# Block of spatial gating, state-space scan and product-key expert lookup

A Trainium2 kernel in Tile, and a series of changes to it. Each change is traced through the code, then its result is given.

The kernel handles 1024 tokens as three groups of 2, 3 and 3 blocks of 128; `front` runs the gated mixing, the state-space scan, the output projection and the expert key scores of one group. The operands of each `mm3` product are split into high and low parts by `A` and `V`, and `mm3` adds three of the four partial products in PSUM. Scan state, `yacc`, `x1_d` and the key scores pass between stages through `dram` tiles, while `raw`, `whi`, `wlo`, `mt` and `row` tiles rotate through a fixed number of slots each. Two groups fetch expert rows with indirect loads on `POOL`, and the last group computes all experts densely. Expert work is interleaved with later `front` code, and waits derived from each tile's accesses order engines, DMAs and slot reuse.

## The inputs

The reference program's inputs, by name, type and shape:

~~~text
x: float32 [1, 1024, 1024]
p: float32 [1, 1, 1024, 256]
w_in: float32 [1, 1024, 10272]
b_gate: float32 [1, 2048]
gm_ln_g: float32 [1, 1024]
gm_ln_b: float32 [1, 1024]
gm_w_s: float32 [1, 8, 128, 128]
gm_b_s: float32 [1, 8, 128]
gm_w_out: float32 [1, 1024, 1024]
ssd_conv_w: float32 [1, 4, 4096]
ssd_conv_b: float32 [1, 4096]
ssd_dt_bias: float32 [1, 32]
ssd_a_log: float32 [1, 32]
ssd_d: float32 [1, 32]
ssd_norm_w: float32 [1, 2048]
ssd_w_out: float32 [1, 2048, 1024]
w_o: float32 [1, 1024, 1024]
ln1_g: float32 [1, 1024]
ln1_b: float32 [1, 1024]
peer_w_q: float32 [1, 1024, 2048]
peer_k1: float32 [1, 8, 128, 128]
peer_k2: float32 [1, 8, 128, 128]
peer_u: float32 [1, 16384, 1024]
peer_v: float32 [1, 16384, 1024]
ple_w_proj: float32 [1, 256, 1024]
ple_w_gate: float32 [1, 1024, 1024]
ple_b_gate: float32 [1, 1024]
ln2_g: float32 [1, 1024]
ln2_b: float32 [1, 1024]
~~~

## The kernel

This version passes the check below. Parts that the changes do not touch are left out, as marked.

~~~python
import math
from contextlib import ExitStack
import concourse.bass as bass
import concourse.tile as tile
from concourse import mybir
from concourse._compat import with_exitstack
F32 = mybir.dt.float32
F32R = mybir.dt.float32r
I32 = mybir.dt.int32
U32 = mybir.dt.uint32
BF16 = mybir.dt.bfloat16
AF = mybir.ActivationFunctionType
OP = mybir.AluOpType
PSUM = bass.MemoryType.PSUM
DRAM = bass.MemoryType.DRAM
D = 1024
S = 1024
KD = D // 128
GROUPS = [(2, "gather"), (3, "gather"), (3, "dense")]
NG = len(GROUPS)
I2B = 8
TC, GI = 32, 4
AHEAD = (22, 20, 6)
NCOL = 32
HEADS = 8
TOPK = 16
OFF = [sum(TOPK // (a + 1) for a in range(n)) for n in range(TOPK + 1)]
PAIRS = HEADS * TOPK
O1_ACT = 1
LAG = 6
QLAG = 4
TOGETHER = 2000
NOSYNC = mybir.DependencyInfo(mybir.DependencyClass.NoSync, mybir.DependencyReason.DATA)
RING = 12
PARTS = 2
VDVE = (0, 0, 0, 0)
BESIDE = 3
CST = 300
AHEAD_W = (150, 20)
AHEAD_G, AHEAD_E = 300, 60
LEAD = 50
UNIT = 5.35
SIDE = (0.82, 0.78, 0.80, 0.66, 0.78)
ALPHA = 2 ** 0.25
EPS = 1e-5
def chain(gens):
    for g in gens:
        yield from g
def take(g, n):
    for _ in range(n):
        yield next(g)
def merge(*gens):
    done = [[0.0, i, g, n] for i, (g, n) in enumerate(gens)]
    while done:
        d = min(done)
        c = next(d[2], None)
        if c is None:
            done.remove(d)
        else:
            d[0] += c / d[3]
            yield c if d[1] < 2 else 0.0
def rows(ap, off, n, parts=128, stride=0):
    return bass.AP(tensor=ap.tensor, offset=ap.offset + off, ap=[[stride, parts], [1, n]])
@with_exitstack
def block_kernel(ctx, tc, a, out):
    nc = tc.nc
    V, A, PE, DMA, POOL = nc.vector, nc.scalar, nc.tensor, nc.sync, nc.gpsimd
    cst = ctx.enter_context(tc.tile_pool(name="cst", bufs=1))
    dram = ctx.enter_context(tc.tile_pool(name="dram", bufs=1, space=DRAM))
    ring = ctx.enter_context(tc.tile_pool(name="ring", bufs=RING))
    peer = ctx.enter_context(tc.tile_pool(name="peer", bufs=1))
    wp = ctx.enter_context(tc.tile_pool(name="wp", bufs=2))
    psv = ctx.enter_context(tc.tile_pool(name="psv", bufs=1, space=PSUM))
    ident = cst.tile([128, 128], F32, name="ident")
    tri = cst.tile([128, 128], F32, name="tri")
    ones = cst.tile([128, 128], F32, name="ones")
    iota16 = cst.tile([128, TOPK], BF16, name="iota16")
    off16 = cst.tile([128, TOPK], BF16, name="off16")
    doff16 = cst.tile([128, TOPK], BF16, name="doff16")
# ... lines 80 to 82 left out
    eps = cst.tile([128, 1], F32, name="eps")
# ... lines 84 to 91 left out
    def load(name, shape, src=None):
        t = cst.tile(shape, F32, name="c_" + name)
        DMA.dma_start(t, a[name] if src is None else src)
        return t
    hist = cst.tile([128, 32, 3], F32, name="hist")
    with tc.high_priority(offset=-CST):
# ... lines 98 to 106 left out
        nega = cst.tile([128, NCOL], F32, name="nega")
# ... lines 108 to 110 left out
    def split(hi, lo, src):
        A.copy(hi, src)
        V.tensor_sub(lo, src, hi.bitcast(F32))
    def weights(src, k, n):
        raw = wp.tile([128, k, n], F32, name="raw", tag="raw", bufs=4)
        hi = wp.tile([128, k, n], F32R, name="whi", tag="whi", bufs=3)
        lo = wp.tile([128, k, n], F32R, name="wlo", tag="wlo", bufs=3)
        with tc.high_priority(offset=AHEAD_W[0]):
            DMA.dma_start(raw, src)
        with tc.high_priority(offset=AHEAD_W[1]):
            A.copy(hi, raw)
            V.tensor_sub(lo, raw, hi.bitcast(F32))
        return hi, lo
    def mm3(p, lhs, rhs, start, stop, skip=False):
        (lh, ll), (rh, rl) = lhs, rhs
        PE.matmul(p, lhsT=lh, rhs=rh, start=start, stop=False, skip_group_check=skip)
        PE.matmul(p, lhsT=lh, rhs=rl, start=False, stop=False, skip_group_check=skip)
        PE.matmul(p, lhsT=ll, rhs=rh, start=False, stop=stop, skip_group_check=skip)
    def channel_major(src, xh, xl):
        hi, lo = weights(src, KD, 128)
        p = ps["mm"].tile([128, xh.shape[2]], F32, name="mm")
        for k in range(KD):
            mm3(p, (hi[:, k], lo[:, k]), (xh[:, k], xl[:, k]), k == 0, k == KD - 1)
        return p
    def token_major(src, xh, xl, nk=KD):
        nb = xh.shape[2] // 128
        pp = [ps["mm"].tile([128, min(2, nb - c), 256], F32, name="mm") for c in range(0, nb, 2)]
        for kk in range(0, nk, 4):
            n = min(4, nk)
            hi, lo = weights(src[kk // 4], n, 256)
            for c in range(nb):
                for k in range(n):
                    t = slice(c * 128, c * 128 + 128)
                    mm3(pp[c // 2][:, c % 2, :], (xh[:, kk + k, t], xl[:, kk + k, t]),
                        (hi[:, k], lo[:, k]), kk + k == 0 and c % 2 == 0, kk + k == nk - 1, True)
        return [(slice(2 * i, 2 * i + p.shape[1]), p) for i, p in enumerate(pp)]
    def rstd_of(var, n, pool):
        sd = pool.tile([128, n], F32, name="sd", tag="sd", bufs=2)
        A.activation(sd, var, AF.Sqrt, bias=eps)
        V.reciprocal(sd, sd)
        return sd
    def normalize(x, st, pool):
        mv = pool.tile([128, 2], F32, name="mv", tag="mv", bufs=2)
        V.bn_aggr(mv, st)
        rs = rstd_of(mv[:, 1:2], 1, pool)
        nm = pool.tile([128, 1], F32, name="nm", tag="nm", bufs=2)
        V.scalar_tensor_tensor(nm, mv[:, 0:1], -1.0, rs, op0=OP.mult, op1=OP.mult)
        A.activation(x, x, AF.Identity, scale=rs, bias=nm)
# ... lines 159 to 161 left out
    def prepare(gi):
        T = GROUPS[gi][0] * 128
# ... lines 164 to 166 left out
        xp = es.enter_context(tc.tile_pool(name="xp", bufs=1, side=where))
        xh = xp.tile([128, KD, T], F32R, name="xh")
        xl = xp.tile([128, KD, T], F32R, name="xl")
        with tc.tile_pool(name="xr", bufs=4, side=where) as xr:
            for k in range(KD):
                raw = xr.tile([128, T], F32, name="xraw")
# ... lines 173 to 175 left out
    def front(gi):
        NB, mode = GROUPS[gi]
        T = NB * 128
# ... lines 179 to 185 left out
        psm = ps["mm"] = ps_es[0].enter_context(tc.tile_pool(name="psm", bufs=4, space=PSUM))
        pst = ps["mt"] = ps_es[0].enter_context(tc.tile_pool(name="pst", bufs=2, space=PSUM))
        phase[0] = 0
        tk_es = ExitStack()
        if selects:
            tk_[0] = tk_es.enter_context(tc.tile_pool(name="tk", bufs=1, side=other))
        previous = chain(list(selects))
        selects.clear()
        def beside(n=BESIDE):
            for _ in range(n):
                next(previous, None)
        with tc.tile_pool(name="ga", bufs=1, side=side_) as ga, \
                tc.tile_pool(name="gb", bufs=2, side=side_) as gb:
            wst = ga.tile([128, 8, 128], F32, name="wst")
            DMA.dma_start(wst, a["wst"])
            add = ga.tile([128, 8, 128], F32, name="add")
            DMA.dma_start(add, rows(a["gmbs"], 0, 1024))
            V.tensor_mul(wst, wst, tri[:, None, :].to_broadcast([128, 8, 128]))
            v = ga.tile([128, NB, 1024], F32, name="v")
            st = ga.tile([128, NB, 4, 6], F32, name="st")
# ... lines 206 to 212 left out
            with tc.tile_pool(name="sd", bufs=1, side=side_) as sd:
                raw = wp.tile([128, KD, NCOL], F32, name="raw", tag="raw", bufs=4)
                DMA.dma_start(raw, a["w_dt"])
                dh = wp.tile([128, KD, NCOL], F32R, name="whi", tag="whi", bufs=3)
                dl = wp.tile([128, KD, NCOL], F32R, name="wlo", tag="wlo", bufs=3)
                split(dh, dl, raw)
                pw = psm.tile([NCOL, T], F32, name="mm")
                for k in range(KD):
                    mm3(pw, (dh[:, k], dl[:, k]), (xh[:, k], xl[:, k]), k == 0, k == KD - 1)
                dtw = gb.tile([NCOL, T], F32, name="dtw", tag="t1", bufs=3)
                A.copy(dtw, pw)
                pd = pst.tile([128, NB, NCOL], F32, name="mt", tag="mt")
# ... lines 225 to 227 left out
                dt = xp.tile(sh, F32, name="dt")
                V.tensor_add(dt, pd, dtb[:, None, :].to_broadcast(sh))
                e = sd.tile(sh, F32, name="e")
                A.activation(e, dt, AF.Abs)
                A.activation(e, e, AF.Exp, scale=-1.0)
                r = sd.tile(sh, F32, name="r")
# ... lines 234 to 237 left out
                q = sd.tile(sh, F32, name="q")
# ... lines 239 to 242 left out
                V.scalar_tensor_tensor(dt, dt, 0.0, q, op0=OP.max, op1=OP.add)
                V.tensor_mul(e, dt, nega[:, None, :].to_broadcast(sh))
                pc = pst.tile([128, 2, NB * NCOL], F32, name="mt", tag="mt")
                dtaf = e.rearrange("p c h -> p (c h)")
                PE.matmul(pc[:, 0, :], lhsT=tri, rhs=dtaf, start=True, stop=True)
                PE.matmul(pc[:, 1, :], lhsT=ones, rhs=dtaf, start=True, stop=True)
                acs = xp.tile(sh, F32, name="acs")
                acsf = acs.rearrange("p c h -> p (c h)")
                A.copy(acsf, pc[:, 0, :])
                cdec = xp.tile(sh, F32, name="cdec")
                A.activation(cdec.rearrange("p c h -> p (c h)"), pc[:, 1, :], AF.Exp)
                dtd = xp.tile(sh, F32, name="dtd")
# ... lines 255 to 258 left out
                pt = pst.tile([NB * NCOL, 128], F32, name="mt", tag="mt")
                PE.transpose(pt, acsf, ident)
                act = sd.tile([NB * NCOL, 128], F32, name="q")
                A.copy(act, pt)
                arow = dram.tile([NCOL, NB, 128], F32, name=f"arow{gi}")
                for c in range(NB):
                    A.dma_start(arow[:, c, :], act[c * NCOL:(c + 1) * NCOL, :])
            for c in range(NB):
                normalize(v[:, c], st[:, c], gb)
            for g4 in range(0, 8, 4):
                pr = pst.tile([128, 4, 128], F32, name="mt", tag="mt")
                PE.matmul(pr.rearrange("p g t -> p (g t)"), lhsT=ones,
                          rhs=wst[:, g4:g4 + 4].rearrange("p g t -> p (g t)"), start=True, stop=True)
                for g in range(g4, g4 + 4):
                    V.scalar_tensor_tensor(add[:, g], pr[:, g - g4], gmb[:, g:g + 1], add[:, g],
                                           op0=OP.mult, op1=OP.add)
            gh = ga.tile([128, 8, T], F32R, name="gh")
            gl = ga.tile([128, 8, T], F32R, name="gl")
            for g in range(8):
                p = channel_major(a["w_u"][g], xh, xl)
                ug = gb.tile([128, T], F32, name="ug", tag="t1", bufs=3)
                A.activation(ug, p, AF.Gelu_apprx_tanh)
                pm = pst.tile([128, NB, 128], F32, name="mt", tag="mt")
                for c in range(NB):
                    PE.matmul(pm[:, c, :], lhsT=v[:, c, g * 128:g * 128 + 128], rhs=wst[:, g, :],
                              start=True, stop=True)
                mix = gb.tile([128, NB, 128], F32, name="mix")
# ... lines 286 to 293 left out
            m0, late = [], []
            for j in range(8):
                pg = channel_major(a["w_g"][j], xh, xl)
                sg = gb.tile([128, T], F32, name="sg", tag="t1", bufs=3)
                A.activation(sg, pg, AF.Sigmoid, bias=bgate[:, j:j + 1])
                if late:
                    A.dma_start(*late.pop())
                py = channel_major(a["gm_w_out"][j], gh, gl)
                V.tensor_mul(sg, sg, py)
                m0.append(dram.tile([128, T], F32, name=f"m0_{gi}_{j}"))
                late.append((m0[j], sg))
                beside()
                yield 2 * unit
            A.dma_start(*late.pop())
# ... lines 308 to 310 left out
        phase[0] = 1
        yacc = []
        sc = ExitStack()
        yp = sc.enter_context(tc.tile_pool(name="yp", bufs=1, side=side_))
        yfh = yp.tile([128, 8, T], F32R, name="yfh")
        yfl = yp.tile([128, 8, T], F32R, name="yfl")
        rrow = yp.tile([128, T], F32, name="rrow")
        with tc.tile_pool(name="sa", bufs=1, side=side_) as sa, tc.tile_pool(name="sb", bufs=2, side=side_) as sb:
            def conv(p, u, name):
                xin = sb.tile([128, T + 3], F32, name="xin")
                if gi > 0:
                    V.tensor_copy(xin[:, :3], hist[:, u, :])
                else:
                    V.memset(xin[:, :3], 0.0)
                A.copy(xin[:, 3:], p)
                if gi < NG - 1:
                    V.tensor_copy(hist[:, u, :], xin[:, T:])
                xc = sb.tile([128, T], F32, name=name, bufs=1 if name == "bT" else 2)
                A.activation(xc, xin[:, 3:], AF.Identity, bias=convb[:, u:u + 1], scale=convw[:, u, 3:4])
                for s in (1, 2, 3):
                    V.scalar_tensor_tensor(xc, xin[:, 3 - s:T + 3 - s], convw[:, u, 3 - s:4 - s], xc,
                                           op0=OP.mult, op1=OP.add)
                A.activation(xc, xc, AF.Silu)
                return xc
            bT, cT, xs, zs, arows, btok, cbm, pvs = [{} for _ in range(8)]
            def make_bc(g):
                bT[g] = conv(channel_major(a["w_xbc"][16 + g], xh, xl), 16 + g, "bT")
                yield unit
                cT[g] = conv(channel_major(a["w_xbc"][24 + g], xh, xl), 24 + g, "cT")
                yield unit
            def make_x(j):
                arows[j] = sb.tile([128, 2, T], F32, name="arow_t")
                DMA.dma_start(arows[j], bass.AP(tensor=arow.tensor, offset=arow.offset + 2 * j * T,
                                                ap=[[0, 128], [T, 2], [1, T]]))
                if gi > 0:
                    pvs[j] = sb.tile([128, 2, 64], F32, name="p0")
                    DMA.dma_start(pvs[j], state_d[gi - 1, j])
                xs[j] = conv(channel_major(a["w_xbc"][j], xh, xl), j, "xs")
                yield unit
                zp = channel_major(a["w_z"][j], xh, xl)
                zs[j] = sb.tile([128, T], F32, name="zs")
                A.activation(zs[j], zp, AF.Silu)
                yield unit
            def core_g(g):
                pb = pst.tile([128, NB, 128], F32, name="mt", tag="mt")
                for c in range(NB):
                    PE.transpose(pb[:, c, :], bT[g][:, c * 128:c * 128 + 128], ident)
                btok[g] = sa.tile([128, NB, 128], F32, name="btok")
                A.copy(btok[g], pb)
                pcb = pst.tile([128, NB, 128], F32, name="mt", tag="mt")
                for c in range(NB):
                    t = slice(c * 128, c * 128 + 128)
                    PE.matmul(pcb[:, c, :], lhsT=bT[g][:, t], rhs=cT[g][:, t], start=True, stop=True)
                cbm[g] = sa.tile([128, NB, 128], F32, name="cbm")
                V.tensor_mul(cbm[g], pcb, tri[:, None, :].to_broadcast([128, NB, 128]))
            def core(j):
                g = j // 2
                arow_t = arows.pop(j)
                hs = slice(2 * j, 2 * j + 2)
                dec = sa.tile([128, 2, NB, 128], F32, name="dec")
# ... lines 371 to 375 left out
                ce = sa.tile([128, 2, T], F32, name="ce")
                A.activation(ce, arow_t, AF.Exp)
                px = pst.tile([128, NB, 2, 64], F32, name="mt", tag="mt")
                for c in range(NB):
                    PE.transpose(px[:, c].rearrange("p h d -> p (h d)"), xs[j][:, c * 128:c * 128 + 128], ident)
                xdt = sa.tile([128, NB, 2, 64], F32, name="xdt")
                xdd = sa.tile([128, NB, 2, 64], F32, name="xdd")
                for o, sc_ in ((xdd, dtd), (xdt, dt)):
                    V.tensor_mul(o, px, sc_[:, :, hs].unsqueeze(3).to_broadcast([128, NB, 2, 64]))
                pst_ = pst.tile([128, NB, 2, 64], F32, name="mt", tag="mt")
                for c in range(NB):
                    PE.matmul(pst_[:, c].rearrange("p h d -> p (h d)"), lhsT=btok[g][:, c, :],
                              rhs=xdd[:, c].rearrange("p h d -> p (h d)"), start=True, stop=True)
                pv = sa.tile([128, NB, 2, 64], F32, name="pv")
                p0 = pvs.pop(j, None)
                for c in range(NB if gi < NG - 1 else NB - 1):
                    if c + gi == 0:
                        A.copy(pv[:, 1], pst_[:, 0])
                        continue
                    for h in range(2):
                        V.scalar_tensor_tensor(pv[:, (c + 1) % NB, h], (pv[:, c] if c else p0)[:, h],
                                               cdec[:, c, 2 * j + h:2 * j + h + 1], pst_[:, c, h],
                                               op0=OP.mult, op1=OP.add)
                if gi < NG - 1:
                    state_d[gi, j] = dram.tile([128, 2, 64], F32, name=f"state_{gi}_{j}")
                V.tensor_mul(dec, dec, cbm[g].unsqueeze(1).to_broadcast([128, 2, NB, 128]))
                V.tensor_mul(ce, ce, cT[g].unsqueeze(1).to_broadcast([128, 2, T]))
                yield 0.2 * unit
                py = pst.tile([128, NB, 128], F32, name="mt", tag="mt")
                for c in range(NB):
                    for h in range(2):
                        o = py[h * 64:h * 64 + 64, c, :]
                        PE.matmul(o, lhsT=xdt[:, c, h, :], rhs=dec[:, h, c, :], start=True, stop=(c + gi == 0),
                                  tile_position=(0, h * 64))
                        if c + gi > 0:
                            PE.matmul(o, lhsT=(pv[:, c] if c else p0)[:, h, :], rhs=ce[:, h, c * 128:c * 128 + 128],
                                      start=False, stop=True, tile_position=(0, h * 64))
                y = sa.tile([128, T], F32, name="y")
                V.scalar_tensor_tensor(y, xs.pop(j), dcol[:, j:j + 1], py.rearrange("p c t -> p (c t)"),
                                       op0=OP.mult, op1=OP.add)
                V.tensor_mul(y, y, zs.pop(j))
                sq = rrow if j == 0 else sa.tile([128, T], F32, name="sq")
                A.activation(sq, y, AF.Square)
                if gi < NG - 1:
                    A.dma_start(state_d[gi, j], pv[:, 0])
# ... lines 421 to 427 left out
            def first_half():
                for j in range(8):
                    p = channel_major(a["ssd_w_out"][j, 0], yfh, yfl)
                    o = sb.tile([128, T], F32, name="yo")
                    A.copy(o, p)
                    yacc.append(dram.tile([128, T], F32, name=f"yacc_{gi}_{j}"))
                    A.dma_start(yacc[j], o)
                    yield unit
# ... lines 436 to 447 left out
            ss = psm.tile([128, T], F32, name="mm")
            PE.matmul(ss, lhsT=ones, rhs=rrow, start=True, stop=True)
            A.activation(rrow, ss, AF.Sqrt, bias=eps, scale=1.0 / 2048)
            V.reciprocal(rrow, rrow)
        mp_es = ExitStack()
        mp = mp_es.enter_context(tc.tile_pool(name="mp", bufs=1, side=other))
        mh = mp.tile([128, 8, T], F32R, name="mh")
        ml = mp.tile([128, 8, T], F32R, name="ml")
        with tc.tile_pool(name="mb", bufs=2, side=side_) as mb:
            for j in range(8):
                ya = mb.tile([128, T], F32, name="ya")
                m0t = mb.tile([128, T], F32, name="m0t")
# ... lines 460 to 462 left out
                sg = mb.tile([128, T], F32, name="sg")
# ... lines 464 to 474 left out
        q0 = q0_es.enter_context(tc.tile_pool(name="q0", bufs=1, side=side_))
        x1 = q0.tile([128, NB, 1024], F32, name="x1")
        st = q0.tile([128, NB, 4, 6], F32, name="st")
        for c in range(NB):
            DMA.dma_start(x1[:, c], a["x"][t0 + c * 128:t0 + c * 128 + 128, :])
        plb = q0.tile([128, 1024], F32, name="plb")
        qa_es = ExitStack()
        lq = qa_es.enter_context(tc.tile_pool(name="lq", bufs=1, side=side_))
        lg = lq.tile([128, 1024], F32, name="lg")
        lb = lq.tile([128, 1024], F32, name="lb")
        pT = lq.tile([128, 2, T], F32, name="pT")
        DMA.dma_start(pT, a["pT"][:, :, t0:t0 + T])
        DMA.dma_start(lg, rows(a["ln1_g"], 0, 1024))
        DMA.dma_start(lb, rows(a["ln1_b"], 0, 1024))
        DMA.dma_start(plb, rows(a["ple_b_gate"], 0, 1024))
        ph = lq.tile([128, 2, T], F32R, name="ph")
        pl = lq.tile([128, 2, T], F32R, name="pl")
        for u in range(4):
            for cc, p in token_major(a["w_o"][u], mh, ml):
                s = x1[:, cc, u * 256:u * 256 + 256]
                V.scalar_tensor_tensor(s, s, ALPHA, p, op0=OP.mult, op1=OP.add)
            for c in range(NB):
                V.bn_stats(st[:, c, u, :], x1[:, c, u * 256:u * 256 + 256])
            if u == 1:
                split(ph, pl, pT)
            yield 2 * unit
        mp_es.close()
        proj = q0.tile([128, NB, 1024], F32, name="proj")
        with tc.tile_pool(name="qa", bufs=1, side=side_) as qa, tc.tile_pool(name="qb", bufs=2, side=side_) as qb:
            for c in range(NB):
                mv = qb.tile([128, 2], F32, name="mv")
                V.bn_aggr(mv, st[:, c])
                rs = rstd_of(mv[:, 1:2], 1, qb)
                V.scalar_tensor_tensor(x1[:, c], x1[:, c], mv[:, 0:1], lg, op0=OP.subtract, op1=OP.mult)
                V.scalar_tensor_tensor(x1[:, c], x1[:, c], rs, lb, op0=OP.mult, op1=OP.add)
            for u in range(4):
                for cc, p in token_major([a["ple_w_proj"][u]], ph, pl, 2):
                    A.copy(proj[:, cc, u * 256:u * 256 + 256], p)
                yield 0.5 * unit
            if mode == "gather":
                for c in range(NB):
                    x1_d[gi, c] = dram.tile([128, 1024], F32, name=f"x1_{gi}_{c}")
                    A.dma_start(x1_d[gi, c], x1[:, c])
            for c in range(NB):
                for k4 in range(2):
                    pt = pst.tile([128, 4, 128], F32, name="mt", tag="mt")
                    for k in range(4):
                        kk = 4 * k4 + k
                        PE.transpose(pt[:, k, :], x1[:, c, kk * 128:kk * 128 + 128], ident)
                    sl = (slice(None), slice(4 * k4, 4 * k4 + 4), slice(c * 128, c * 128 + 128))
                    split(xh[sl], xl[sl], pt)
            vi = qa.tile([128, NB, 2, 16, TOPK], F32, name="vi")
            for u in range(16):
                p = channel_major(a["w_q"][u], xh, xl)
                if u % 2 == 0:
                    k2 = qb.tile([128, 2, 128], F32, name="kT")
                    with tc.high_priority(offset=AHEAD_W[0]):
                        DMA.dma_start(k2, a["kT"][:, u:u + 2, :])
                kT = k2[:, u % 2]
                qT = qb.tile([128, T], F32, name="qT")
                A.copy(qT, p)
                pk = pst.tile([128, NB, 128], F32, name="mt", tag="mt")
                for c in range(NB):
                    PE.matmul(pk[:, c, :], lhsT=qT[:, c * 128:c * 128 + 128], rhs=kT,
                              start=True, stop=True)
                sk = qb.tile([128, NB, 128], F32, name="sk")
                A.copy(sk, pk)
                for c in range(NB):
                    top16(sk[:, c, :], vi[:, c, 0, u, :], vi[:, c, 1, u, :].bitcast(U32), qb, 128)
                yield 1.16 * unit
            for c in range(NB):
                vi_d[gi, c] = dram.tile([128, 2, 16, TOPK], F32, name=f"vi_{gi}_{c}")
                DMA.dma_start(vi_d[gi, c], vi[:, c])
        qa_es.close()
        if mode == "gather":
            with tc.tile_pool(name="pb", bufs=2, side=side_) as qb:
                prepare(gi + 1)
                yield from ple(gi, NB, x1, proj, xh, xl, plb, qb)
            q0_es.close()
            es.close()
# ... lines 555 to 557 left out
        ahp = ah_es.enter_context(tc.tile_pool(name="ahp", bufs=2, side="right"))
        tk_[0] = tk_es.enter_context(tc.tile_pool(name="tk", bufs=1, side="right"))
        ahead = dense_scores(gi, xh, xl, ahp)
        with tc.tile_pool(name="pb", bufs=2) as qb:
# ... lines 562 to 574 left out
    def ple(gi, NB, x1, proj, xh, xl, plb, qb):
        base_d[gi] = dram.tile([NB, 128, 1024], F32, name=f"base_{gi}")
        for u in range(4):
            cs = slice(u * 256, u * 256 + 256)
            sg = qb.tile([128, NB, 256], F32, name="psg")
            for cc, p in token_major(a["ple_w_gate"][u], xh, xl):
                V.tensor_add(sg[:, cc], p, plb[:, None, cs].to_broadcast([128, p.shape[1], 256]))
            A.activation(sg, sg, AF.Sigmoid)
            V.tensor_mul(sg, sg, proj[:, :, cs])
            V.scalar_tensor_tensor(sg, x1[:, :, cs], ALPHA, sg, op0=OP.mult, op1=OP.add)
            DMA.dma_start(base_d[gi][:, :, cs].rearrange("c p n -> p c n"), sg)
            yield 2 * UNIT * NB / 4
    def top16(src, val, ind, pool, n):
        rest = pool.tile([128, n], F32, name="rest", tag="rest")
        V.max(val[:, 0:8], src)
        V.max_index(ind[:, 0:8], val[:, 0:8], src)
        V.match_replace(rest, val[:, 0:8], src, -3.0e38)
        V.max(val[:, 8:16], rest)
        V.max_index(ind[:, 8:16], val[:, 8:16], rest)
    def select(gi, c):
        mode, tk = GROUPS[gi][1], tk_[0]
        vi = tk.tile([128, 2, 16, TOPK], F32, name="vit")
        DMA.dma_start(vi, vi_d[gi, c])
        best = tk.tile([128, HEADS, TOPK], F32, name="best")
        pos = tk.tile([128, HEADS, TOPK], U32, name="pos")
        vv = vi[:, 0].rearrange("p (h s) k -> p h s k", s=2)
        cand = tk.tile([128, HEADS, OFF[TOPK]], F32, name="cand")
# ... lines 602 to 614 left out
        ib = tk.tile([128, 16, TOPK], BF16, name="ib")
        V.tensor_copy(ib, vi[:, 1].bitcast(U32))
        ii = ib.rearrange("p (h s) k -> p h s k", s=2)
        d1 = tk.tile([128, HEADS, TOPK], BF16, name="d1")
        V.tensor_copy(d1[:, :, 0:1], ii[:, :, 0, 0:1])
        V.tensor_sub(d1[:, :, 1:], ii[:, :, 0, 1:], ii[:, :, 0, :TOPK - 1])
        pf = tk.tile([128, HEADS, TOPK], BF16, name="pf")
# ... lines 622 to 624 left out
        cmp = tk.tile(sh, BF16, name="cmp")
        tmp = tk.tile(sh, BF16, name="tmp")
        wide = tk.tile([128, H2, TOPK, 4], F32, name="wide")
        ob = tk.tile([128, H2, TOPK], BF16, name="ob")
        sel = [tk.tile([128, HEADS, TOPK], F32, name=f"sel{n}") for n in range(2)]
        def total(out):
            V.tensor_add(tmp[:, :, :, :8], tmp[:, :, :, :8], tmp[:, :, :, 8:])
            V.tensor_add(wide, tmp[:, :, :, :4], tmp[:, :, :, 4:8])
            V.tensor_add(wide[:, :, :, :2], wide[:, :, :, :2], wide[:, :, :, 2:])
            V.tensor_add(out, wide[:, :, :, 0], wide[:, :, :, 1])
# ... lines 635 to 652 left out
        pr = tk.tile([128, HEADS, TOPK], F32, name="pr")
        V.tensor_sub(pr, best, best[:, :, 0:1].to_broadcast(sh3))
        A.activation(pr, pr, AF.Exp)
        sm = tk.tile([128, HEADS, 1], F32, name="sm")
# ... lines 657 to 660 left out
        pt = ps["mt"].tile([128, 512], F32, name="mt", tag="mt")
        if mode == "gather":
            idx_t[gi, c] = peer.tile([128, PAIRS], I32, name=f"idx{gi}_{c}")
            idxT_t[gi, c] = peer.tile([128, PAIRS], I32, name=f"idxT{gi}_{c}")
            ixT = idxT_t[gi, c].rearrange("p (n q r) -> p n q r", n=PARTS, q=4)
            for p in range(PARTS):
                part = slice(p * PP, p * PP + PP)
                ixf = tk.tile([128, PARTS, PP], F32, name="ixf")
# ... lines 669 to 672 left out
            gate_t[gi, c] = peer.tile([128, PAIRS], F32, name=f"gate{gi}_{c}")
            A.copy(gate_t[gi, c], prf)
        else:
            for n, q in enumerate((sel[0], sel[1], prf)):
                PE.transpose(pt[:, n * 128:n * 128 + 128], q, ident)
            sT = tk.tile([128, 3, 128], F32, name="sT")
            A.copy(sT, pt[:, :384].rearrange("p (n t) -> p n t", n=3))
            sel_t[gi, c] = dram.tile([128, 3, 128], F32, name=f"sel_{gi}_{c}")
            DMA.dma_start(sel_t[gi, c], sT)
        yield 3.0
    def finish_base(src):
        t = peer.tile([128, 1024], F32, name="x1b", tag="x1b", bufs=2)
        POOL.dma_start(t, src)
        return t
    def finish_loads():
        ts = [ring.tile([128, 1024], F32, name="row", tag="row") for _ in range(2)]
        for t, n in zip(ts, ("ln2_g", "ln2_b")):
            POOL.dma_start(t, rows(a[n], 0, 1024))
        return ts
    def finish(acc, psum, g, b, r0, pool):
        if psum is not None:
            V.tensor_add(acc, acc, psum)
        st = pool.tile([128, 2, 6], F32, name="st")
        for h in range(2):
            V.bn_stats(st[:, h, :], acc[:, h * 512:h * 512 + 512])
        normalize(acc, st, pool)
        V.tensor_mul(acc, acc, g)
        V.tensor_add(acc, acc, b)
        DMA.dma_start(out[r0:r0 + 128, :], acc)
    PP, QR = PAIRS // PARTS, 32 // PARTS
    def twice(ap):
        return ap.unsqueeze(1).to_broadcast([128, PARTS, PP])
    def transposed(out, pt, src):
        PE.transpose(pt, src.rearrange("p h k -> p (h k)"), ident)
        for h in range(PARTS):
            V.tensor_copy(out[h * PP:h * PP + PP], pt[h * PP:h * PP + PP].rearrange(
                "p (q h r) -> p q h r", h=PARTS, r=QR)[:, :, h, :])
    zws = [peer.tile([128, 4, 4, 32], F32, name=f"zw{n}") for n in range(2)]
    for zw in zws:
        V.memset(zw, 0.0)
    def zdiag(zw, h, i):
        part = zw[h * PP:h * PP + PP]
        return bass.AP(tensor=zw.tensor, offset=part.offset + h * QR + 4 * i,
                       ap=[list(part.ap[0]), [128, 4], [33, 4]])
    zdirty = [[], []]
    def gather(tab, ix):
        t = ring.tile([128, 1024], F32, name="row", tag="row")
        g = POOL.indirect_dma_start(out=t, out_offset=None, in_=a[tab],
                                    in_offset=bass.IndirectOffsetOnAxis(ap=ix, axis=0))
        for u in users:
            u[0] -= 1
            if u[0] == 0:
                tc.add_manual_dep(u[1], g.ins.name, NOSYNC, reason="gathers run ahead")
        users[:] = [u for u in users if u[0] > 0]
        return t
    act_t = {}
    def experts_u(gi, c):
        x1 = peer.tile([128, 1024], F32, name="x1b", tag="x1b", bufs=2)
        POOL.dma_start(x1, x1_d[gi, c])
        act = peer.tile([128, PAIRS], F32, name="act")
        for k in range(PAIRS):
# ... lines 734 to 736 left out
            if k % PP == PP - 1:
                with tc.high_priority(offset=LEAD):
                    part = slice(k + 1 - PP, k + 1)
                    A.activation(act[:, part], act[:, part], AF.Gelu_apprx_tanh)
                    w = act_t[gi, c, k // PP] = peer.tile([128, PARTS, PP], F32, name="actd", bufs=2)
                    V.tensor_mul(w, twice(act[:, part]), twice(gate_t[gi, c][:, part]))
            yield 1.47
    def experts_v(gi, c, r0, part):
        if part == 0:
            pacc_[0] = psv.tile([128, 1024], F32, name="pacc")
# ... lines 747 to 749 left out
        wT = peer.tile([128, 4, QR], F32, name="wT", bufs=2)
        with tc.high_priority(offset=LEAD):
            transposed(wT, ps["mm"].tile([128, 128], F32, name="mm"), act_t[gi, c, part])
        for r in range(QR):
# ... lines 754 to 769 left out
            def product(h, q):
                return PE.matmul(pacc[q * 32:q * 32 + 32, h * 512:h * 512 + 512],
                                 lhsT=zws[z][:, q, r % 4, :], rhs=ts[q][:, h * 512:h * 512 + 512],
                                 start=(part == 0 and r == 0), stop=(part == parts - 1 and r == QR - 1),
                                 tile_position=(0, q * 32), skip_group_check=True).ins
            first = product(0, 3)
            users.append([QLAG, first])
            with tc.high_priority(offset=TOGETHER):
                for h, q in ((0, 2), (0, 1), (0, 0), (1, 3), (1, 2), (1, 1), (1, 0)):
                    tc.add_manual_dep(product(h, q), first.name, NOSYNC, reason="side by side")
        if last:
            finish(acc, pacc, g, b, r0, peer)
    def experts_v_dve(gi, c, r0, part):
# ... lines 783 to 793 left out
        if part == PARTS - 1:
            finish(acc, pacc_[0] if VDVE[c] < PARTS else None, g, b, r0, peer)
    pacc_, vacc_ = [None], [None]
    def experts(blocks):
        first = chain([experts_u(*b[:2]) for b in blocks])
        second = [(experts_v if part < PARTS - VDVE[b[1]] else experts_v_dve)(*b, part)
                  for b in blocks for part in range(PARTS)]
        yield from take(first, PP)
        for n, g in enumerate(second):
            if n == len(second) - 1:
                yield from g
            else:
                yield from merge((g, 1.0), (take(first, PP), 1.0))
    def dense_scores(gi, xh, xl, pool):
        for i2 in range(sum(AHEAD)):
            p = channel_major(a["peer_uT"][i2], xh, xl)
            w = pool.tile([128, xh.shape[2]], F32, name="sah")
            A.activation(w, p, AF.Gelu_apprx_tanh)
            s_d[gi, i2] = dram.tile([128, xh.shape[2]], F32, name=f"s_{gi}_{i2}")
            A.dma_start(s_d[gi, i2], w)
            yield UNIT * xh.shape[2] / 512
    def dense_gates(gi, NB, pst):
        with tc.tile_pool(name="da", bufs=1) as da, tc.tile_pool(name="db", bufs=3) as db:
            iota = da.tile([128, 128], F32, name="iota")
            POOL.iota(iota, pattern=[[1, 128]], base=0, channel_multiplier=0,
                      allow_small_or_imprecise_dtypes=True)
            T = NB * 128
            sT = da.tile([128, 3, T], F32, name="sT")
            for c in range(NB):
                DMA.dma_start(sT[:, :, c * 128:c * 128 + 128], sel_t[gi, c])
            g_d[gi] = dram.tile([T // TC, 128, 128 * TC], F32, name=f"g_{gi}")
            for c in range(T // TC):
                gt = db.tile([128, 128, TC], F32, name="gt", bufs=2)
                for n4 in range(0, TC, 4):
                    p = pst.tile([128, 4, 128], F32, name="mt", tag="mt")
                    for i in range(4):
                        n = c * TC + n4 + i
                        o1 = db.tile([128, 128], F32, name="o1")
                        if i < O1_ACT:
                            A.activation(o1, iota, AF.Abs, scale=-1.0, bias=sT[:, 0, n:n + 1])
                            A.activation(o1, o1, AF.Relu, scale=-1.0, bias=1.0)
                        else:
                            V.tensor_scalar(o1, iota, sT[:, 0, n:n + 1], None, op0=OP.is_equal)
                        o2 = db.tile([128, 128], F32, name="o2")
                        V.tensor_scalar(o2, iota, sT[:, 1, n:n + 1], sT[:, 2, n:n + 1],
                                        op0=OP.is_equal, op1=OP.mult)
                        PE.matmul(p[:, i, :], lhsT=o1, rhs=o2, start=True, stop=True)
                    A.copy(gt[:, :, n4:n4 + 4].rearrange("p i t -> p t i"), p)
                    yield 1.2
                gf = gt.rearrange("p i t -> p (i t)")
                for b in range(0, 128 * TC, 2048):
                    A.dma_start(g_d[gi][c, :, b:b + 2048], gf[:, b:b + 2048])
    def dense(gi, t0, NB, xh, xl):
        T = NB * 128
        with tc.tile_pool(name="ea", bufs=1) as ea, tc.tile_pool(name="eb", bufs=2) as eb, \
                tc.tile_pool(name="pse", bufs=2, space=PSUM) as pse, \
                tc.tile_pool(name="pso", bufs=4, space=PSUM) as pso:
            ps["mm"] = pse
            acc = ea.tile([128, NB, 1024], F32, name="eacc")
            for c in range(NB):
                DMA.dma_start(acc[:, c], base_d[gi][c])
            st = ea.tile([128, NB, 2, 6], F32, name="bnst")
            n_st, n_b = sum(AHEAD) // I2B, 128 // I2B
            key = {b: (b + 0.5) / n_st if b < n_st else (b - n_st + 0.5) / (n_b - n_st) for b in range(n_b)}
            order = sorted(range(n_b), key=lambda b: -key[b])
            gte, ready = [None], {}
            def piece(i2):
                if i2 % GI == 0:
                    gte[0] = eb.tile([128, T // TC, GI, TC], F32, name="gte")
                    with tc.high_priority(offset=AHEAD_G):
                        DMA.dma_start(gte[0].rearrange("p c i t -> p c (i t)"),
                                      g_d[gi][:, :, i2 * TC:(i2 + GI) * TC].rearrange("c p n -> p c n"))
                w = eb.tile([128, T], F32, name="ew", bufs=4)
                if i2 < sum(AHEAD):
# ... lines 868 to 874 left out
                ready[i2] = [eb.tile([128, T], F32R, name=n, bufs=I2B + 5) for n in ("ewh", "ewl")]
# ... lines 876 to 879 left out
            for step, b in enumerate(order):
# ... lines 881 to 883 left out
                for h in range(2):
                    po = [pso.tile([128, 512], F32, name="po") for c in range(NB)]
                    for i in range(0, I2B, 2):
                        vh, vl = weights(a["peer_vd"][(b * I2B + i) // 2, h], 2, 512)
                        for c in range(NB):
                            t = slice(c * 128, c * 128 + 128)
                            for k in range(2):
                                wh, wl = ready[b * I2B + i + k]
                                mm3(po[c], (wh[:, t], wl[:, t]), (vh[:, k], vl[:, k]),
                                    i + k == 0, i + k == I2B - 1)
                        yield UNIT * NB / 4
# ... lines 895 to 897 left out
                    for c in range(NB):
                        o = acc[:, c, h * 512:h * 512 + 512]
                        with tc.high_priority(offset=AHEAD_E):
                            V.tensor_add(o, o, po[c])
                        if last:
                            V.bn_stats(st[:, c, h, :], o)
            for c in range(NB):
                normalize(acc[:, c], st[:, c], ea)
                V.tensor_mul(acc[:, c], acc[:, c], lg)
                V.tensor_add(acc[:, c], acc[:, c], lb)
                DMA.dma_start(out[t0 + c * 128:t0 + c * 128 + 128, :], acc[:, c])
    side = []
    r0 = 0
    for gi in range(NG):
        owed = 0.0
        for cost in front(gi):
# ... lines 914 to 916 left out
            while side and owed > 0:
                step = next(side[0], None)
                if step is None:
                    side.pop(0)
                else:
                    owed -= step
        if GROUPS[gi][1] == "gather":
# ... lines 924 to 926 left out
    if side:
        ps["mm"] = ctx.enter_context(tc.tile_pool(name="psl", bufs=1, space=PSUM))
# ... lines 929 to 934 left out
    def chan(w):
        k, n = w.shape
        return w.reshape(k // 128, 128, n // 128, 128).transpose(2, 1, 0, 3)
    def tok(w):
        k, n = w.shape
        return w.reshape(k // 512, 4, 128, n // 256, 256).transpose(3, 0, 2, 1, 4)
    def col(v):
        return v.reshape(-1, 128).T
# ... lines 943 to 981 left out
def kernel(**inputs):
# ... lines 983 to 986 left out
    for name, v in _layout(inputs).items():
        arrays[f"in_{name}_dram"] = v
        args[name] = nc.dram_tensor(f"in_{name}_dram", v.shape, mybir.dt.from_np(v.dtype),
                                    kind="ExternalInput").ap()
    out = nc.dram_tensor("out_0_dram", (S, D), F32, kind="ExternalOutput").ap()
# ... lines 992 to 996 left out
~~~

## The check

Each version is built for the chip and then run in the instruction-level simulator with its race detector on. The run must end, and the outputs must be finite and agree with the reference within bounds. A version can fail by a data race (a PSUM bank conflict among them), a semaphore race, a deadlock, NaN or inf, wrong values, a read of memory that it has not written, or a refusal by the build. The simulator fills memory that was never written with NaN and refuses most reads of bytes that still belong to an earlier tile. Tile gives a tile its slot at its first write; tiles of one tag take their slots in the order in which the code first writes them, while other ready work may be reordered; a deadlock over slots is found when the kernel is built.

## Change 1, to the kernel above

~~~diff
--- before.py
+++ after.py
@@ -431,7 +431,7 @@
                     o = sb.tile([128, T], F32, name="yo")
                     A.copy(o, p)
                     yacc.append(dram.tile([128, T], F32, name=f"yacc_{gi}_{j}"))
-                    A.dma_start(yacc[j], o)
+                    DMA.dma_start(yacc[j], o)
                     yield unit
             yield from make_bc(0)
             yield from make_x(0)
@@ -507,6 +507,9 @@
                 rs = rstd_of(mv[:, 1:2], 1, qb)
                 V.scalar_tensor_tensor(x1[:, c], x1[:, c], mv[:, 0:1], lg, op0=OP.subtract, op1=OP.mult)
                 V.scalar_tensor_tensor(x1[:, c], x1[:, c], rs, lb, op0=OP.mult, op1=OP.add)
+                if mode == "gather":
+                    x1_d[gi, c] = dram.tile([128, 1024], F32, name=f"x1_{gi}_{c}")
+                    DMA.dma_start(x1_d[gi, c], x1[:, c])
             for u in range(4):
                 for cc, p in token_major([a["ple_w_proj"][u]], ph, pl, 2):
                     A.copy(proj[:, cc, u * 256:u * 256 + 256], p)
~~~

The change moves the `yacc` store from the `A` queue to `DMA`, and in gather mode adds a `DMA` store of each normalized `x1[:, c]`, while the later `x1_d` store stays. Two things are to be checked: whether a second `dram` tile named `x1_{gi}_{c}` can be written and read after the first one, and whether each `yacc[j]` store completes before its tile is read back.

`dram` has `bufs=1`, and both tiles of one `(gi, c)` carry the name `x1_{gi}_{c}`. The first is touched by one instruction, `DMA.dma_start(x1_d[gi, c], x1[:, c])`, which needs only the normalized `x1[:, c]`. The later `A.dma_start` writes the second tile. Between the two stores the code writes `proj` and leaves `x1[:, c]` alone, so both tiles carry the same rows. `experts_u` loads the tile in the dictionary entry, behind that tile's own store.

Each `yacc[j]` has its own name and one writer, the store of `o`. The Trainium skill's page "DMA: Bandwidth & Descriptors" states that a shared queue does not order dependent DMAs and that the full completion count does. That wait comes from the tile's access history, whichever engine issues the store. The two `yo` slots also stay held until their stores complete. Every load that `A.copy(o, p)` depends on is an ancestor of the store, so none of them can stand behind it on `DMA`.

Verdict: it passes the check.

Result: the version passed the check.

## Change 2, on top of change 1

~~~diff
--- before.py
+++ after.py
@@ -514,10 +514,6 @@
                 for cc, p in token_major([a["ple_w_proj"][u]], ph, pl, 2):
                     A.copy(proj[:, cc, u * 256:u * 256 + 256], p)
                 yield 0.5 * unit
-            if mode == "gather":
-                for c in range(NB):
-                    x1_d[gi, c] = dram.tile([128, 1024], F32, name=f"x1_{gi}_{c}")
-                    A.dma_start(x1_d[gi, c], x1[:, c])
             for c in range(NB):
                 for k4 in range(2):
                     pt = pst.tile([128, 4, 128], F32, name="mt", tag="mt")
~~~

The change deletes the later gather-mode loop that made `x1_d` tiles and stored `x1[:, c]` through the `A` queue, leaving the store in the normalization loop. Two things are to be checked: whether `x1[:, c]` has its final value when the remaining store reads it, and whether every `x1_d[gi, c]` that `experts_u` loads is assigned and written beforehand.

The remaining store stands directly after the two `V.scalar_tensor_tensor` instructions that apply `mv[:, 0:1]`, `lg`, `rs` and `lb` to `x1[:, c]`. It reads the bytes that they write, so it waits for the second of them. From there `x1` is only an input: the transposes read it and write `pt`, and `ple` reads `x1[:, :, cs]` and writes `sg`. The stored rows are the final ones.

The deleted loop ran under `mode == "gather"` over `range(NB)`, the same condition and range as the remaining store. That makes two entries for group 0 and three for group 1, each now assigned once. Each assignment stands earlier in `front` than the deleted one did, so whatever came after the old entry also comes after the new one. `POOL.dma_start(x1, x1_d[gi, c])` in `experts_u` reads the tile that the remaining store fills, and waits for it as its writer. There is now one tile per name.

Verdict: it passes the check.

Result: the version passed the check.

## Change 3, to the kernel above

~~~diff
--- before.py
+++ after.py
@@ -526,11 +526,8 @@
             vi = qa.tile([128, NB, 2, 16, TOPK], F32, name="vi")
             for u in range(16):
                 p = channel_major(a["w_q"][u], xh, xl)
-                if u % 2 == 0:
-                    k2 = qb.tile([128, 2, 128], F32, name="kT")
-                    with tc.high_priority(offset=AHEAD_W[0]):
-                        DMA.dma_start(k2, a["kT"][:, u:u + 2, :])
-                kT = k2[:, u % 2]
+                kT = qb.tile([128, 128], F32, name="kT", bufs=3)
+                DMA.dma_start(kT, a["kT"][:, u, :])
                 qT = qb.tile([128, T], F32, name="qT")
                 A.copy(qT, p)
                 pk = pst.tile([128, NB, 128], F32, name="mt", tag="mt")
@@ -810,7 +807,7 @@
             w = pool.tile([128, xh.shape[2]], F32, name="sah")
             A.activation(w, p, AF.Gelu_apprx_tanh)
             s_d[gi, i2] = dram.tile([128, xh.shape[2]], F32, name=f"s_{gi}_{i2}")
-            A.dma_start(s_d[gi, i2], w)
+            DMA.dma_start(s_d[gi, i2], w)
             yield UNIT * xh.shape[2] / 512
     def dense_gates(gi, NB, pst):
         with tc.tile_pool(name="da", bufs=1) as da, tc.tile_pool(name="db", bufs=3) as db:
@@ -842,7 +839,7 @@
                     yield 1.2
                 gf = gt.rearrange("p i t -> p (i t)")
                 for b in range(0, 128 * TC, 2048):
-                    A.dma_start(g_d[gi][c, :, b:b + 2048], gf[:, b:b + 2048])
+                    DMA.dma_start(g_d[gi][c, :, b:b + 2048], gf[:, b:b + 2048])
     def dense(gi, t0, NB, xh, xl):
         T = NB * 128
         with tc.tile_pool(name="ea", bufs=1) as ea, tc.tile_pool(name="eb", bufs=2) as eb, \
@@ -897,8 +894,7 @@
                             yield UNIT * NB / 4
                     for c in range(NB):
                         o = acc[:, c, h * 512:h * 512 + 512]
-                        with tc.high_priority(offset=AHEAD_E):
-                            V.tensor_add(o, o, po[c])
+                        V.tensor_add(o, o, po[c])
                         if last:
                             V.bn_stats(st[:, c, h, :], o)
             for c in range(NB):
~~~

The change loads `kT` once per `u` with three buffers, moves the `s_d` and `g_d` stores to `DMA`, and drops the raised priority on the `acc` addition. Two things are to be checked: whether each `kT` slot is reused only after the `pk` matmuls have read it, and whether the four `po` slots are always released so that the next half can proceed.

Each `kT` tile is written by one load of `a["kT"][:, u, :]` and read by the `NB` matmuls into `pk` of the same `u`. With `bufs=3` the load for `u` takes the slot of `u - 3`, and a slot is released only after all accessors of its tile. The matmuls of `u - 3` depend on no later key load, so each of the 16 loads gets its slot in turn. The pair tile gave the same keys through `k2[:, u % 2]`.

`pso` has 4 slots, and each half takes 3, since the dense group has `NB` of 3. One `po` collects 4 weight tiles times 2 values of `k` times 3 matmuls, 24 in all, and `V.tensor_add(o, o, po[c])` ends its use. That add needs its own 24 matmuls and the earlier value of `o`, nothing from the next half. Dropping the priority moves the add but adds no dependency, and work that waits for its slot comes after it. The `s_d` and `g_d` stores still hold `sah` and `gt` until they complete, on `DMA` as on `A`.

Verdict: it passes the check.

Result: the version passed the check.

## Change 4, on top of change 3

~~~diff
--- before.py
+++ after.py
@@ -393,11 +393,12 @@
                         A.copy(pv[:, 1], pst_[:, 0])
                         continue
                     for h in range(2):
-                        V.scalar_tensor_tensor(pv[:, (c + 1) % NB, h], (pv[:, c] if c else p0)[:, h],
+                        V.scalar_tensor_tensor(pv[:, (c + 1) % NB, h], pv[:, c, h],
                                                cdec[:, c, 2 * j + h:2 * j + h + 1], pst_[:, c, h],
                                                op0=OP.mult, op1=OP.add)
                 if gi < NG - 1:
                     state_d[gi, j] = dram.tile([128, 2, 64], F32, name=f"state_{gi}_{j}")
+                    DMA.dma_start(state_d[gi, j], pv[:, 0])
                 V.tensor_mul(dec, dec, cbm[g].unsqueeze(1).to_broadcast([128, 2, NB, 128]))
                 V.tensor_mul(ce, ce, cT[g].unsqueeze(1).to_broadcast([128, 2, T]))
                 yield 0.2 * unit
@@ -526,8 +527,11 @@
             vi = qa.tile([128, NB, 2, 16, TOPK], F32, name="vi")
             for u in range(16):
                 p = channel_major(a["w_q"][u], xh, xl)
-                kT = qb.tile([128, 128], F32, name="kT", bufs=3)
-                DMA.dma_start(kT, a["kT"][:, u, :])
+                if u % 2 == 0:
+                    k2 = qb.tile([128, 2, 128], F32, name="kT")
+                    with tc.high_priority(offset=AHEAD_W[0]):
+                        DMA.dma_start(k2, a["kT"][:, u:u + 2, :])
+                kT = k2[:, u % 2]
                 qT = qb.tile([128, T], F32, name="qT")
                 A.copy(qT, p)
                 pk = pst.tile([128, NB, 128], F32, name="mt", tag="mt")
~~~

The change makes the state recurrence read `pv[:, c, h]` for every `c`, adds a `DMA` store of `pv[:, 0]` to `state_d`, and restores the paired `k2` load. Two things are to be checked: whether `pv[:, 0]` contains the incoming state when the recurrence reads it at `c == 0` with `gi > 0`, and whether both stores to `state_d[gi, j]` leave the outgoing state there.

`pv` is a new `sa` tile for each `j`, while `make_x` loads the incoming state into `pvs[j]`, popped as `p0`. For `gi = 0`, the `c + gi == 0` branch writes `pv[:, 1]`, and `c = 1` reads that and writes `pv[:, 0]`. For `gi = 1`, `NB` is 3 and the branch is not taken. The first recurrence instruction, at `c = 0` and `h = 0`, writes `pv[:, 1, 0]` and reads `pv[:, 0, 0]`. The recurrence writes `pv[:, 0]` only at `c = 2`, where `(c + 1) % NB` is 0.

So in the first `core` of group 1 the read meets bytes that `pv` has not written. Pools such as `ga`, closed before `sa` opened on the same `side_`, used that memory before, and the simulator refuses most reads of bytes that still belong to an earlier tile, this `V.scalar_tensor_tensor` read among them. On the chip the leftover values would enter the state.

Both stores to `state_d[gi, j]` copy the same `pv[:, 0]`, unchanged between them, so the second repeats the first. In group 1 the bad read comes before either store.

Verdict: it reads memory that it has not written, or goes out of bounds.

Result: the version read memory that it had not written, or went out of bounds.

~~~text
RuntimeError: Attempt to read data for sbuf tensor pv_8793 (id: 1180) accessed memory that's potentially conflicting with
  - v_6530 (line 204, id: 866)
~~~
